# A change to a kernel

A Trainium2 kernel in raw Bass for eight cores. Each change is traced through the code before it is run; then its result is given, and at the end why.

## The inputs

From the reference program:

~~~python
D_MODEL = 1024
BATCH = 8
SEQ = 2048
DEPTH = 4
DEC_BATCH = 128
DEC_SEQ = 8
PAST_LEN = 16384
PAGE_SIZE = 128
E_MIX = 2 * D_MODEL
HEAD_DIM = 128
W_A = 6 * HEAD_DIM
W_B = 4 * HEAD_DIM
W_C = E_MIX - W_A - W_B
N_HEADS_A = W_A // HEAD_DIM
CHUNK = 128
POOL_WINDOWS = (2, 4, 8, 16)
N_POOL_GROUPS = len(POOL_WINDOWS)
POOL_GW = W_B // N_POOL_GROUPS
POOL_BUF = max(POOL_WINDOWS) - 1
CONV_W = 3
CONV_BUF = CONV_W - 1
EPS = 1e-6
IN_WIDTHS = (W_A, W_A, W_A, W_B, W_B, W_C, W_C, W_C, W_C)
IN_TOTAL = sum(IN_WIDTHS)
IN_SPLITS = tuple(int(s) for s in np.cumsum(IN_WIDTHS)[:-1])
kernel_name = "hymba_style_gmlp_pool_shortconv_decode_step"
def setup_inputs(seed: int = 0) -> dict:
    key = jax.random.key(seed)
    ks = jax.random.split(key, 16)
    f = jnp.float32
    nrm = lambda k, s: jax.random.normal(k, s, dtype=f)
    return {
        "x_prompt": nrm(ks[0], (BATCH, SEQ, D_MODEL)),
        "x_sample": nrm(ks[1], (DEC_BATCH, DEC_SEQ, D_MODEL)),
        "state_pool": nrm(ks[2], (DEPTH, DEC_BATCH, POOL_BUF, W_B)),
        "state_conv": nrm(ks[3], (DEPTH, DEC_BATCH, CONV_BUF, W_C)) * 0.5,
        "pre_norm_g": 1.0 + 0.05 * nrm(ks[4], (DEPTH, D_MODEL)),
        "w_in": nrm(ks[5], (DEPTH, D_MODEL, IN_TOTAL)) * D_MODEL ** -0.5,
        "v_norm_g": 1.0 + 0.05 * nrm(ks[6], (DEPTH, W_A)),
        "w_spatial": nrm(ks[7], (DEPTH, N_HEADS_A, CHUNK, CHUNK)) * CHUNK ** -0.5,
        "b_spatial": 1.0 + 0.1 * nrm(ks[8], (DEPTH, N_HEADS_A, CHUNK)),
        "w_pool_group": nrm(ks[9], (DEPTH, N_POOL_GROUPS, POOL_GW, POOL_GW)) * POOL_GW ** -0.5,
        "pool_scale": 1.0 + 0.1 * nrm(ks[10], (DEPTH, W_B)),
        "conv_w": nrm(ks[11], (DEPTH, CONV_W, W_C)) * CONV_W ** -0.5,
        "w_out": nrm(ks[12], (DEPTH, E_MIX, D_MODEL)) * E_MIX ** -0.5,
        "post_norm_g": 1.0 + 0.05 * nrm(ks[13], (DEPTH, D_MODEL)),
    }
~~~

## The kernel

This version passes the check below. Parts that the changes do not touch are left out, as marked.

~~~python
import numpy as np
from contextlib import ExitStack
import concourse.bass as bass
import concourse.mybir as mybir
from concourse.bass_utils import run_bass_kernel_spmd
F32 = mybir.dt.float32
BF16 = mybir.dt.bfloat16
AF = mybir.ActivationFunctionType
ALU = mybir.AluOpType
DEPTH = 4
D = 1024
SEQ = 2048
NCORE = 8
SB = 16
ST = 8
WA, WB, WC = 768, 512, 768
EPS = 1e-6
OFF_U, OFF_V, OFF_ZA, OFF_P, OFF_ZB, OFF_XC, OFF_BG, OFF_CG, OFF_ZC = (
    0, 768, 1536, 2304, 2816, 3328, 4096, 4864, 5632)
POOL_W = (2, 4, 8, 16)
HB = 15
NT = 17
NTOK = NT * 128
CHUNKS = [(0, 512), (512, 512), (1024, 512), (1536, 512), (2048, 128)]
NCH = 5
# ... lines 26 to 32 stand in the diff
    cols = []
    for gi in GI_ORDER:
        cols += [("p", gi, OFF_P + gi * 128), ("zb", gi, OFF_ZB + gi * 128)]
    for h in range(6):
        cols += [("za", h, OFF_ZA + h * 128), ("u", h, OFF_U + h * 128)]
    for c in range(6):
        cols += [("zc", c, OFF_ZC + c * 128), ("cg", c, OFF_CG + c * 128),
                 ("xc", c, OFF_XC + c * 128), ("bg", c, OFF_BG + c * 128)]
    return cols
TILE_COLS = tile_columns()
def host_consts():
# ... lines 44 to 48 left out
    for gi, w in enumerate(POOL_W):
        fac[:, gi, :] = w / np.minimum(np.arange(16) + 1, w)
    return cb.reshape(128, 256), np.ascontiguousarray(fac.reshape(128, 64))
class Res:
    __slots__ = ("w", "r")
    def __init__(self):
        self.w = None
        self.r = {}
# ... lines 57 to 70 left out
def toks_of(rs):
    out = []
    for r in rs:
        if r.w is not None:
            out.append(r.w)
        out.extend(r.r.values())
    return out
def emit(q, fn, reads=(), writes=(), dsem=None, extra=()):
    deps = {}
    def add(tok):
        if tok is None:
            return
        s, v = tok
        k = id(s)
        if k in SHARED:
            v = SHARED[k].count
        if k not in deps or deps[k][1] < v:
            deps[k] = (s, v)
    for r in reads:
        add(r.w)
    for w in writes:
        add(w.w)
        for tok in w.r.values():
            add(tok)
    for tok in extra:
        add(tok)
    for k, (s, v) in deps.items():
        if q.is_pe and s is q.sem:
            continue
        if q.waited.get(k, 0) >= v:
            continue
        q.h.wait_ge(s, v)
        q.waited[k] = v
    ins = fn(q.h)
    if dsem is not None:
        dsem.count += 16
        ins.then_inc(dsem.sem, 16)
        tok = (dsem.sem, dsem.count)
    else:
        q.count += 1
        ins.then_inc(q.sem, 1)
        tok = (q.sem, q.count)
    for w in writes:
        w.w = tok
        w.r = {}
    for r in reads:
        k = id(tok[0])
        if k not in r.r or r.r[k][1] < tok[1]:
            r.r[k] = tok
    return tok
def build_nc():
    nc = bass.Bass("TRN2", target_bir_lowering=False)
    def din(name, shape):
        return nc.dram_tensor(name, list(shape), F32, kind="ExternalInput").ap()
    def dout(name, shape):
        return nc.dram_tensor(name, list(shape), F32, kind="ExternalOutput").ap()
    x_in = din("x_in", [NT, 128, D])
    sp_in = din("sp_in", [DEPTH, 128, 4 * SB * 23])
# ... lines 129 to 135 left out
    w_sp = din("w_sp", [DEPTH, 128, 768])
    w_spd = din("w_spd", [DEPTH, 128, 768])
    w_pg = din("w_pg", [DEPTH, 128, 512])
# ... lines 139 to 141 left out
    cstb_d = din("cstb", [128, 256])
    fac_d = din("fac", [128, 64])
    y_o = dout("y_o", [NT, 128, D])
    nsp_p = dout("nsp_p", [DEPTH, 128, 4 * HB])
    nsc_p = dout("nsc_p", [DEPTH, 128, 12])
    nsp_s = dout("nsp_s", [DEPTH, 128, 4 * SB * 23])
    nsc_s = dout("nsc_s", [DEPTH, 128, 6 * SB * 10])
    vs_o = dout("vs_o", [DEPTH, 128, WA])
    x_mid = nc.dram_tensor("x_mid", [NT, 128, D], F32, kind="Internal").ap()
    with ExitStack() as es:
        E = es.enter_context
        def sb(name, shape, dt):
            return E(nc.sbuf_tensor("sb_" + name, list(shape), dt))
        PE = Q(nc.tensor, E(nc.semaphore("s_pe")), is_pe=True)
        ACT = Q(nc.scalar, E(nc.semaphore("s_act")))
        DVE = Q(nc.vector, E(nc.semaphore("s_dve")))
        POOL = Q(nc.gpsimd, E(nc.semaphore("s_pool")))
        SP = Q(nc.sync, E(nc.semaphore("s_sp")))
        all_dsems = []
        def mk_dsem(name, shared=False):
            d = DSem(E(nc.semaphore(name)), shared)
            all_dsems.append(d)
            return d
        ps = E(nc.psum_tensor("ps", [128, 4096], F32))
        bank_res = [Res() for _ in range(8)]
# ... lines 167 to 172 stand in the diff
        stp = sb("stp", [128, 4, HB], F32)
        stc = sb("stc", [128, 6, 2], F32)
        wmt = sb("wmt", [128, 6, 128], BF16)
        bdt = sb("bdt", [128, 6, 128], BF16)
        wpg = sb("wpg", [128, 4, 128], BF16)
        pre_bc = sb("pre_bc", [128, D], F32)
        post_bc = sb("post_bc", [128, D], F32)
# ... lines 180 to 209 stand in the diff
        d_wout = [mk_dsem(f"d_wo{i}") for i in range(16)]
# ... lines 211 to 218 stand in the diff
                p += 1
            if p + n > 8:
                p = 0
            st["bank"] = p + n
            return p
        def alloc_ar(n=1):
            p = st["ar"]
            if p + n > NAR or p < st["lo"]:
                p = st["lo"]
            st["ar"] = p + n
            return p
        def alloc_stat():
            p = st["stat"]
            st["stat"] = (p + 1) % 8
            return p
        def bank(b, n=512):
            return ps[:, 512 * b:512 * b + n]
        def s16(ap):
            return ap.rearrange("p (s k) -> p s k", k=ST)
        slot_res = [Res() for _ in range(NSLOT)]
        slot_owner = [None] * NSLOT
# ... lines 240 to 246 stand in the diff
            a = pending[0]
            n = a.n
            pos = ring_pos[0]
            if pos + n > NSLOT:
                if any(slot_owner[s] is not None for s in range(pos, NSLOT)):
                    return False
                pos = 0
            if any(slot_owner[s] is not None for s in range(pos, pos + n)):
                return False
            pending.pop(0)
            a.slots = list(range(pos, pos + n))
            a.res = [slot_res[s] for s in a.slots]
            for s in a.slots:
                slot_owner[s] = a
            ring_pos[0] = pos + n
            flat = ring[:, pos * 1024:(pos + n) * 1024]
            a.ap = flat.rearrange("p (k e) -> p k e", k=8)
            if n == 1:
                emit(POOL, lambda g: g.dma_start(out=flat, in_=a.src), writes=a.res, dsem=d_ring[pos])
# ... lines 266 to 272 stand in the diff
                     writes=[r], dsem=d_wv[k], extra=ex)
                a.kres.append(r)
            return True
        def pump():
            while ring_try():
                pass
        def release(a):
            for s in a.slots:
                slot_owner[s] = None
            pump()
        def need(a):
            while not hasattr(a, "slots"):
                assert ring_try(), "weight ring deadlock"
            return a
        W = []
# ... lines 288 to 299 left out
        def act(out, in_, func, reads, writes, scale=1.0, accum=None):
            kw = {}
            if accum is not None:
                kw["accum_out"] = accum
            return emit(ACT, lambda a: a.activation(out=out, in_=in_, func=func, scale=scale, **kw),
                        reads=reads, writes=writes)
        def tt(out, in0, in1, op, reads, writes):
            return emit(DVE, lambda v: v.tensor_tensor(out=out, in0=in0, in1=in1, op=op),
                        reads=reads, writes=writes)
        def stt(out, in0, scalar, in1, op0, op1, reads, writes):
            return emit(DVE, lambda v: v.scalar_tensor_tensor(out=out, in0=in0, scalar=scalar, in1=in1,
                                                              op0=op0, op1=op1),
                        reads=reads, writes=writes)
        def sp_dma(out, in_, reads, writes, dsem):
            return emit(SP, lambda s_: s_.dma_start(out=out, in_=in_), reads=reads, writes=writes, dsem=dsem)
        def pool_dma(out, in_, writes, dsem):
            return emit(POOL, lambda g: g.dma_start(out=out, in_=in_), writes=writes, dsem=dsem)
        def rstd(si):
            col = stats[:, si:si + 1]
            emit(POOL, lambda g: g.tensor_scalar(out=col, in0=col, scalar1=EPS, scalar2=None, op0=ALU.add),
                 reads=[R_stat[si]], writes=[R_stat[si]])
# ... lines 321 to 425 stand in the diff
                        if ci == 0:
                            emit(DVE, lambda v: v.memset(cur[:, 0:16], 0.0), writes=rc)
                        else:
                            prv = pbuf[(ci - 1) % 2]
                            act(cur[:, 0:16], prv[:, 512:528], AF.Copy, reads=[R_pc[(ci - 1) % 2]], writes=rc)
                        act(cur[:, 16:528], bank(b), AF.Copy, reads=[bank_res[b]], writes=rc)
# ... lines 432 to 438 stand in the diff
                            ini = 0.0 if ci == 0 else ar[:, prevS[0], 511:512]
                            rds = rc + ([] if ci == 0 else [R_ar[prevS[0]]])
                            emit(DVE, lambda v: v.tensor_tensor_scan(
                                out=S, data0=cur[:, 16:528], data1=cur[:, 16 - w:528 - w], initial=ini,
# ... lines 443 to 450 stand in the diff
                    else:
                        P = psmp[:, gi]
                        rs = [R["samp"]]
# ... lines 454 to 489 stand in the diff
                wz, wu = need(W[l][("za", h)]), need(W[l][("u", h)])
# ... lines 491 to 514 stand in the diff
                    if ci < 4:
                        bia = bb.unsqueeze(1).to_broadcast([128, nj, 128])
                        tt(so.rearrange("p (n t) -> p n t", t=128), bank(b, n).rearrange("p (n t) -> p n t", t=128),
                           bia, ALU.add, [bank_res[b], R["vb"]], [R_ar[sbb]])
# ... lines 519 to 550 stand in the diff
                        rc = [R_pc[ci % 2]]
                        rd = R_pc if ci % 2 else rc
                        if ci == 0:
                            emit(DVE, lambda v: v.memset(cxb[:, 0:2], 0.0), writes=[R_pc[0]])
                        elif ci == 2:
                            emit(DVE, lambda v: v.tensor_copy(cxb[:, 0:2], cxb[:, 1024:1026]), reads=[R_pc[1]],
                                 writes=[R_pc[0]])
                        tt(cxb[:, o + 2:o + 514], bank(b), ar[:, cg, :], ALU.mult, [bank_res[b], R_ar[cg]], rc)
                        taps = [cxb[:, o + i:o + i + 512] for i in range(3)]
                        yv = ar[:, y, :]
                        if ci == 3:
                            emit(DVE, lambda v: v.tensor_copy(stc[:, c, :], cxb[:, 1024:1026]), reads=rc,
                                 writes=[R["stc"]])
                    else:
                        rd = rc = [R["samp"]]
                        X = csmp[:, c]
                        tt(X[:, :, 2:10], s16(bank(b, n)), s16(ar[:, cg, 0:n]), ALU.mult, [bank_res[b], R_ar[cg]], rc)
                        taps = [X[:, :, i:i + 8] for i in range(3)]
                        yv = s16(ar[:, y, 0:n])
                    emit(ACT, lambda a_: a_.activation(out=yv, in_=taps[0], func=AF.Copy, scale=cw[:, 0:1]),
                         reads=list(rd) + [R["convw"]], writes=[R_ar[y]])
                    for t_ in (1, 2):
# ... lines 573 to 666 stand in the diff
            if l == 0:
                mask_small()
            a_stage(l)
            if not last:
                load_spatial(l + 1)
                load_vb(v_g[l + 1])
# ... lines 673 to 690 stand in the diff
_CACHE = {}
def kernel(x_prompt, x_sample, state_pool, state_conv, pre_norm_g, w_in, v_norm_g,
           w_spatial, b_spatial, w_pool_group, pool_scale, conv_w, w_out, post_norm_g):
    f = lambda a: np.ascontiguousarray(np.asarray(a, dtype=np.float32))
    x_prompt, x_sample, state_pool, state_conv = map(f, (x_prompt, x_sample, state_pool, state_conv))
    pre_norm_g, w_in, v_norm_g, w_spatial, b_spatial = map(f, (pre_norm_g, w_in, v_norm_g, w_spatial, b_spatial))
# ... lines 697 to 700 left out
    L = DEPTH
    cstb, fac = host_consts()
    bc = lambda a: np.ascontiguousarray(np.broadcast_to(a[:, None, :], (L, 128, a.shape[1])))
    wk = w_in.reshape(L, 8, 128, -1)
    w_v = f(wk[:, :, :, OFF_V:OFF_V + WA].transpose(0, 2, 1, 3)).reshape(L, 128, 8 * WA)
    w_t = np.empty((L, len(TILE_COLS), 128, 8, 128), np.float32)
    for i, (_, _, c0) in enumerate(TILE_COLS):
        w_t[:, i] = wk[:, :, :, c0:c0 + 128].transpose(0, 2, 1, 3)
    w_t = w_t.reshape(L, len(TILE_COLS), 128, 1024)
    w_sp = f(w_spatial.transpose(0, 3, 1, 2)).reshape(L, 128, 768)
    w_spd = np.zeros((L, SB, ST, 6, SB, ST), np.float32)
    for s in range(SB):
        w_spd[:, s, :, :, s, :] = w_spatial[:, :, :ST, :ST].transpose(0, 3, 1, 2)
    w_spd = w_spd.reshape(L, 128, 768)
# ... lines 715 to 733 left out
    res = run_bass_kernel_spmd(nc, in_maps, core_ids=list(range(NCORE)))
    rs = res.results
# ... lines 736 to 739 left out
    nsp_p = np.stack([a.transpose(0, 3, 2, 1).reshape(L, HB, WB) for a in g("nsp_p", (L, 128, 4, HB))], axis=1)
    nsc_p = np.stack([a.transpose(0, 3, 2, 1).reshape(L, 2, WC) for a in g("nsc_p", (L, 128, 6, 2))], axis=1)
# ... lines 742 to 746 left out
    return tuple(np.ascontiguousarray(a.astype(np.float32)) for a in (y_p, y_s, nsp_p, nsc_p, nsp_s, nsc_s, vs))
~~~

## The check

Each version is built for the chip and then run in the instruction-level simulator with its race detector on. The run must end, and the outputs must be finite and agree with the reference within bounds. A version can fail by a data race, a semaphore race, a deadlock, NaN or inf, wrong values, a read of memory that it has not written, or a refusal by the build. The simulator fills memory that was never written with NaN and refuses most reads of bytes that still belong to an earlier tile.

## Change 1, to the kernel above

~~~diff
--- before.py
+++ after.py
@@ -26,7 +26,9 @@
 GI_ORDER = (3, 2, 1, 0)
 NSLOT = 8
 NAR = 12
-NHB = 3
+NHB = 4
+OUT_ORDER = (16,) + tuple(range(16))
+VLAG = 3
 PW = 16 + 512
 CW = 2 + 1024
 def tile_columns():
@@ -167,6 +169,7 @@
         cstb = sb("cstb", [128, 2, 128], BF16)
         fac = sb("fac", [128, 4, 16], F32)
         neghalf = sb("neghalf", [128, 1], F32)
+        warm = sb("warm", [128, 1], F32)
         pscale = sb("pscale", [128, DEPTH * 4], F32)
         convw = sb("convw", [128, DEPTH * 6 * 3], F32)
         stats = sb("stats", [128, 8], F32)
@@ -180,30 +183,44 @@
         vb_bc = sb("vb_bc", [128, WA], F32)
         samp = sb("samp", [128, 4 * SB * 23], F32)
         pcx = sb("pcx", [128, max(2 * PW, CW)], F32)
-        hbuf = sb("hbuf", [128, NHB, D], BF16)
-        hT = sb("hT", [128, 8, NTOK], BF16)
-        mix = sb("mix", [128, 16, NTOK], BF16)
+        hbuf = sb("hbuf", [128, NHB - 1, D], BF16)
+        big = sb("big", [128, 24, NTOK], BF16)
         wout = sb("wout", [128, 16, D], BF16)
         ring = sb("ring", [128, NSLOT * 1024], BF16)
         ar = sb("ar", [128, NAR, 512], F32)
-        vn = mix[:, 10:16, :].rearrange("p k t -> p (k t)").rearrange("p (j c) -> p j c", c=WA)
         psmp = samp[:].rearrange("p (g s k) -> p g s k", g=4, s=SB)
         csmp = samp[:, 0:6 * SB * 10].rearrange("p (c s k) -> p c s k", c=6, s=SB)
         pbuf = [pcx[:, i * PW:(i + 1) * PW] for i in range(2)]
         cxb = pcx[:, 0:CW]
         R = {n: Res() for n in (
             "cstb", "fac", "neghalf", "pscale", "convw", "wmt", "bdt", "wpg", "pre", "post", "vb",
-            "samp", "stp", "stc")}
+            "samp", "stp", "stc", "warm")}
         R_pc = [Res(), Res()]
-        R_hb = [Res() for _ in range(NHB)]
-        R_hT = [Res() for _ in range(NT)]
-        R_mix = [[Res() for _ in range(NCH)] for _ in range(16)]
-        R_vn = [Res() for _ in range(NT)]
+        R_hb = [Res() for _ in range(NHB - 1)] + [R["samp"]]
+        hbs_ap = [hbuf[:, i, :] for i in range(NHB - 1)] + [samp[:, 0:D // 2].bitcast(BF16)]
+        R_big = [[Res() for _ in range(NT)] for _ in range(24)]
         R_ar = [Res() for _ in range(NAR)]
         R_stat = [Res() for _ in range(8)]
         R_xd = [Res() for _ in range(NT)]
         R_wout = [Res() for _ in range(16)]
-        mixc_res = [R_mix[10 + c][i] for c in range(6) for i in range(NCH)]
+        def h0(l):
+            return 8 * (l % 2)
+        def mslot(l, k):
+            return 8 - h0(l) + k if k < 8 else (14 + k if k < 10 else 6 + k)
+        def tiles_of(c0, n):
+            return range(c0 // 128, (c0 + n) // 128)
+        def hT_res(l, c0, n):
+            return [R_big[h0(l) + k][j] for k in range(8) for j in tiles_of(c0, n)]
+        def mix_res(l, k, c0, n):
+            return [R_big[mslot(l, k)][j] for j in tiles_of(c0, n)]
+        def mix_ap(l, k, c0, n):
+            return big[:, mslot(l, k), c0:c0 + n]
+        def vn_ap(j):
+            return big[:, 16:22, j * 128:(j + 1) * 128]
+        def vn_res(j):
+            return [R_big[16 + h][j] for h in range(6)]
+        def h6(ap):
+            return ap.rearrange("p (h c) -> p h c", c=128)
         d_c = {n: mk_dsem("d_" + n) for n in (
             "cstb", "fac", "pscale", "convw", "wmt", "bdt", "wpg", "pre", "post", "vb", "samp")}
         d_ar = [mk_dsem(f"d_ar{i}") for i in range(NAR)]
@@ -211,8 +228,11 @@
         d_ring = [mk_dsem(f"d_r{i}") for i in range(NSLOT)]
         d_wv = [mk_dsem(f"d_wv{i}") for i in range(8)]
         d_xst = [mk_dsem(f"d_x{j}") for j in range(NT)]
+        d_tr = [mk_dsem(f"d_t{i}") for i in range(NHB)]
+        d_x0 = [mk_dsem(f"d_x0{i}") for i in range(8)]
+        d_last = [mk_dsem(f"d_l{i}") for i in range(2)]
         d_out = mk_dsem("d_out", True)
-        st = {"bank": 0, "ar": 0, "stat": 0, "lo": 0}
+        st = {"bank": 0, "ar": 0, "stat": 0, "lo": 0, "hb": 0}
         def alloc_banks(n=1):
             p = st["bank"]
             if n == 2 and p % 2 == 1:
@@ -240,7 +260,7 @@
         ring_pos = [0]
         pending = []
         class WT:
-            pass
+            gate = []
         def ring_try():
             if not pending:
                 return False
@@ -266,7 +286,7 @@
                 return True
             a.ap = flat.rearrange("p (k e) -> p k e", k=8)
             a.kres = []
-            ex = toks_of(a.res)
+            ex = toks_of(a.res) + a.gate
             for k in range(8):
                 r = Res()
                 emit(POOL, lambda g: g.dma_start(out=flat[:, k * WA:(k + 1) * WA], in_=a.src[:, k * WA:(k + 1) * WA]),
@@ -321,105 +341,108 @@
             emit(POOL, lambda g: g.tensor_tensor(out=col, in0=col, in1=neghalf[:], op=ALU.pow),
                  reads=[R_stat[si], R["neghalf"]], writes=[R_stat[si]])
             return col
-        def mm8(b, wa, c0, n):
+        def mm8(l, b, wa, c0, n):
             def f(pe):
                 for k in range(8):
-                    ins = pe.matmul(bank(b, n), lhsT=wa.ap[:, k, :], rhs=hT[:, k, c0:c0 + n],
+                    ins = pe.matmul(bank(b, n), lhsT=wa.ap[:, k, :], rhs=big[:, h0(l) + k, c0:c0 + n],
                                     start=(k == 0), stop=(k == 7))
                 return ins
-            emit(PE, f, reads=[R_hT[c0 // 128 + i] for i in range(n // 128)] + wa.res, writes=[bank_res[b]])
+            emit(PE, f, reads=hT_res(l, c0, n) + wa.res, writes=[bank_res[b]])
         xbufs = {}
-        def load_x(l, j):
-            p = (j % 4) * 2
-            xbufs[j] = p
-            src = x_in[j] if l == 0 else x_mid[j]
-            ap = ar[:, p:p + 2, :].rearrange("p a b -> p (a b)")
-            sp_dma(ap, src, [R_xd[j]], [R_ar[p], R_ar[p + 1]], d_ar[p])
-        def xap(j):
-            p = xbufs[j]
-            return ar[:, p:p + 2, :].rearrange("p a b -> p (a b)"), [R_ar[p], R_ar[p + 1]]
-        def norm_sq(j):
-            x, rx = xap(j)
+        def flat2(t):
+            return t.rearrange("p a b -> p (a b)")
+        def ar_buf(p):
+            return flat2(ar[:, p:p + 2, :]), [R_ar[p], R_ar[p + 1]], d_ar[p]
+        def load_x(l, j, buf, gate=()):
+            xbufs[j] = buf
+            ap, res, ds = buf
+            emit(SP, lambda s_: s_.dma_start(out=ap, in_=x_in[j] if l == 0 else x_mid[j]),
+                 reads=[R_xd[j]], writes=res, dsem=ds, extra=gate)
+        def rstd(si):
+            col = stats[:, si:si + 1]
+            emit(POOL, lambda g: g.tensor_scalar(out=col, in0=col, scalar1=EPS, scalar2=None, op0=ALU.add),
+                 reads=[R_stat[si]], writes=[R_stat[si]])
+            emit(POOL, lambda g: g.tensor_tensor(out=col, in0=col, in1=neghalf[:], op=ALU.pow),
+                 reads=[R_stat[si], R["neghalf"]], writes=[R_stat[si]])
+            return col
+        def norm(j):
+            x, rx, _ = xbufs[j]
             si = alloc_stat()
-            hb = j % NHB
-            act(hbuf[:, hb, :], x, AF.Square, reads=rx, writes=[R_hb[hb], R_stat[si]],
+            hb = st["hb"] = (st["hb"] + 1) % NHB
+            act(hbs_ap[hb], x, AF.Square, reads=rx, writes=[R_hb[hb], R_stat[si]],
                 scale=float(D) ** -0.5, accum=stats[:, si:si + 1])
             rstd(si)
-            return si
-        def norm_h(j, si):
-            x, rx = xap(j)
-            hb = j % NHB
-            stt(hbuf[:, hb, :], x, stats[:, si:si + 1], pre_bc[:], ALU.mult, ALU.mult,
+            stt(hbs_ap[hb], x, stats[:, si:si + 1], pre_bc[:], ALU.mult, ALU.mult,
                 reads=rx + [R_stat[si], R["pre"]], writes=[R_hb[hb]])
-        def t_job(j):
-            hb = j % NHB
-            b = alloc_banks()
+            return hb
+        def t_dma(l, j, hb):
+            s0 = h0(l)
+            emit(SP, lambda s_: s_.dma_start_transpose(out=big[:, s0:s0 + 8, j * 128:(j + 1) * 128],
+                                                       in_=hbs_ap[hb]),
+                 reads=[R_hb[hb]], writes=hT_res(l, j * 128, 128), dsem=d_tr[hb])
+        def t_pe(l, j, hb, b):
             pb = bank(b).bitcast(BF16)
             def tr(pe):
                 for k in range(8):
-                    ins = pe.transpose(out=pb[:, k * 128:(k + 1) * 128], in_=hbuf[:, hb, k * 128:(k + 1) * 128],
+                    ins = pe.transpose(out=pb[:, k * 128:(k + 1) * 128], in_=hbs_ap[hb][:, k * 128:(k + 1) * 128],
                                        identity=cstb[:, 0, :])
                 return ins
             emit(PE, tr, reads=[R_hb[hb], R["cstb"]], writes=[bank_res[b]])
-            act(hT[:, :, j * 128:(j + 1) * 128], pb.rearrange("p (k t) -> p k t", k=8), AF.Copy,
-                reads=[bank_res[b]], writes=[R_hT[j]])
-        def v_job(l, j):
-            b = alloc_banks(2)
+            s0 = h0(l)
+            src = pb.rearrange("p (k t) -> p k t", k=8)
+            act(big[:, s0:s0 + 8, j * 128:(j + 1) * 128], src, AF.Copy,
+                reads=[bank_res[b]], writes=hT_res(l, j * 128, 128))
+        def v_mm(l, j, b, ks=range(8)):
             wv = W[l]["v"]
-            br = [bank_res[b], bank_res[b + 1]]
-            def vmm(pe, ks):
+            s0 = h0(l)
+            def f(pe):
                 for k in ks:
                     for (c0, n, bo) in ((0, 512, 0), (512, 256, 1)):
-                        ins = pe.matmul(ps[:, 512 * (b + bo):512 * (b + bo) + n],
-                                        lhsT=hT[:, k, j * 128:(j + 1) * 128], rhs=wv.ap[:, k, c0:c0 + n],
-                                        start=(k == 0), stop=(k == 7))
+                        ins = pe.matmul(bank(b + bo, n), lhsT=big[:, s0 + k, j * 128:(j + 1) * 128],
+                                        rhs=wv.ap[:, k, c0:c0 + n], start=(k == 0), stop=(k == 7))
                 return ins
-            if j == 0:
-                for k in range(8):
-                    emit(PE, lambda pe: vmm(pe, (k,)), reads=[R_hT[j], wv.kres[k]] + wv.res, writes=br)
-            else:
-                emit(PE, lambda pe: vmm(pe, range(8)), reads=[R_hT[j]] + wv.kres + wv.res, writes=br)
-            vps = ps[:, 512 * b:512 * b + WA]
+            emit(PE, f, reads=hT_res(l, j * 128, 128) + [wv.kres[k] for k in ks] + wv.res,
+                 writes=[bank_res[b], bank_res[b + 1]])
+        def v_ew(l, j, b):
+            br = [bank_res[b], bank_res[b + 1]]
+            vps = h6(ps[:, 512 * b:512 * b + WA])
             si = alloc_stat()
-            ju = 8 + j % 2
-            act(ar[:, ju, :].bitcast(BF16)[:, 0:WA], vps, AF.Square, reads=br, writes=[R_ar[ju], R_stat[si]],
+            act(vn_ap(j), vps, AF.Square, reads=br, writes=vn_res(j) + [R_stat[si]],
                 scale=float(WA) ** -0.5, accum=stats[:, si:si + 1])
             rs = rstd(si)
-            ex = toks_of(mixc_res) if j == 0 else []
+            vb3 = h6(vb_bc[:])
             if j == NT - 1:
-                sv = 10
-                sap = ar[:, sv:sv + 2, :].rearrange("p a b -> p (a b)")[:, 0:WA]
-                stt(sap, vps, rs, vb_bc[:], ALU.mult, ALU.mult,
-                    reads=br + [R_stat[si], R["vb"]], writes=[R_ar[sv], R_ar[sv + 1]])
-                sp_dma(vs_o[l], sap, [R_ar[sv], R_ar[sv + 1]], [], d_out)
-                emit(DVE, lambda v: v.tensor_copy(vn[:, j, :], sap), reads=[R_ar[sv], R_ar[sv + 1]],
-                     writes=[R_vn[j]])
+                sap = pcx[:, 0:WA]
+                stt(h6(sap), vps, rs, vb3, ALU.mult, ALU.mult, reads=br + [R_stat[si], R["vb"]], writes=R_pc)
+                sp_dma(vs_o[l], sap, R_pc, [], d_out)
+                emit(DVE, lambda v: v.tensor_copy(vn_ap(j), h6(sap)), reads=R_pc, writes=vn_res(j))
             else:
-                emit(DVE, lambda v: v.scalar_tensor_tensor(out=vn[:, j, :], in0=vps, scalar=rs, in1=vb_bc[:],
-                                                           op0=ALU.mult, op1=ALU.mult),
-                     reads=br + [R_stat[si], R["vb"]], writes=[R_vn[j]], extra=ex)
+                stt(vn_ap(j), vps, rs, vb3, ALU.mult, ALU.mult, reads=br + [R_stat[si], R["vb"]], writes=vn_res(j))
         def load_vb(src):
             sp_dma(vb_bc[:], src, [], [R["vb"]], d_c["vb"])
         def load_wpg(l):
-            pool_dma(wpg[:].rearrange("p a b -> p (a b)"), w_pg[l], [R["wpg"]], d_c["wpg"])
+            pool_dma(flat2(wpg[:]), w_pg[l], [R["wpg"]], d_c["wpg"])
         def load_spatial(l):
-            pool_dma(wmt[:].rearrange("p a b -> p (a b)"), w_sp[l], [R["wmt"]], d_c["wmt"])
-            pool_dma(bdt[:].rearrange("p a b -> p (a b)"), w_spd[l], [R["bdt"]], d_c["bdt"])
+            pool_dma(flat2(wmt[:]), w_sp[l], [R["wmt"]], d_c["wmt"])
+            pool_dma(flat2(bdt[:]), w_spd[l], [R["bdt"]], d_c["bdt"])
         def mask_small():
             m = cstb[:, 1, :].unsqueeze(1).to_broadcast([128, 6, 128])
             tt(wmt[:], wmt[:], m, ALU.mult, [R["wmt"], R["cstb"]], [R["wmt"]])
             tt(bdt[:], bdt[:], m, ALU.mult, [R["bdt"], R["cstb"]], [R["bdt"]])
         def wout_piece(l, k):
             pool_dma(wout[:, k, :], w_out[l, k * 128:(k + 1) * 128, :], [R_wout[k]], d_wout[k])
-        def b_stage(l):
+        def b_stage(l, between):
             prevS = [None]
             for gi in GI_ORDER:
                 w = POOL_W[gi]
                 wp, wz = need(W[l][("p", gi)]), need(W[l][("zb", gi)])
-                for ci, (c0, n) in enumerate(CHUNKS):
-                    b = alloc_banks()
-                    mm8(b, wp, c0, n)
-                    dd = mix[:, 6 + gi, c0:c0 + n]
+                order = (0, 1, 2, 4, 3) if between else range(NCH)
+                for pos, ci in enumerate(order):
+                    c0, n = CHUNKS[ci]
+                    b = alloc_banks()
+                    mm8(l, b, wp, c0, n)
+                    dd = mix_ap(l, 6 + gi, c0, n)
+                    rdd = mix_res(l, 6 + gi, c0, n)
                     if ci < 4:
                         cur = pbuf[ci % 2]
                         rc = [R_pc[ci % 2]]
@@ -432,7 +455,7 @@
                         if gi == 0:
                             if ci == 0:
                                 act(cur[:, 15:16], cur[:, 16:17], AF.Copy, reads=rc, writes=rc)
-                            tt(dd, cur[:, 15:527], cur[:, 16:528], ALU.subtract, rc, [R_mix[6 + gi][ci]])
+                            tt(dd, cur[:, 15:527], cur[:, 16:528], ALU.subtract, rc, rdd)
                         else:
                             s = alloc_ar()
                             S = ar[:, s, :]
@@ -443,8 +466,7 @@
                                 op0=ALU.add, op1=ALU.subtract), reads=rds, writes=[R_ar[s]])
                             if ci == 0:
                                 tt(S[:, 0:16], S[:, 0:16], fac[:, gi, :], ALU.mult, [R_ar[s], R["fac"]], [R_ar[s]])
-                            stt(dd, cur[:, 16:528], float(-w), S, ALU.mult, ALU.add, rc + [R_ar[s]],
-                                [R_mix[6 + gi][ci]])
+                            stt(dd, cur[:, 16:528], float(-w), S, ALU.mult, ALU.add, rc + [R_ar[s]], rdd)
                             prevS[0] = s
                         if ci == 3:
                             act(stp[:, gi, :], cur[:, 528 - HB:528], AF.Copy, reads=rc, writes=[R["stp"]])
@@ -454,36 +476,38 @@
                         act(P[:, :, HB:23], s16(bank(b, n)), AF.Copy, reads=[bank_res[b]], writes=rs)
                         d3 = s16(dd)
                         if gi == 0:
-                            tt(d3, P[:, :, HB - 1:22], P[:, :, HB:23], ALU.subtract, rs, [R_mix[6 + gi][ci]])
+                            tt(d3, P[:, :, HB - 1:22], P[:, :, HB:23], ALU.subtract, rs, rdd)
                         else:
-                            src, rsrc, lead, step = P, rs, HB, 1
+                            src, rsrc, step = P, rs, 1
                             while step < w:
                                 q = alloc_ar()
-                                nl = HB if step * 2 > 15 else lead - step
+                                while q == prevS[0]:
+                                    q = alloc_ar()
                                 ln = (w - 2 * step) + ST
                                 o = ar[:, q, 0:SB * ln].rearrange("p (s k) -> p s k", k=ln)
-                                tot = ln + step
-                                base = src.shape[2] - tot
-                                tt(o, src[:, :, base + step:base + tot], src[:, :, base:base + ln], ALU.add,
+                                base = src.shape[2] - (ln + step)
+                                tt(o, src[:, :, base + step:base + step + ln], src[:, :, base:base + ln], ALU.add,
                                    rsrc, [R_ar[q]])
                                 src, rsrc, step = o, [R_ar[q]], step * 2
-                            stt(d3, P[:, :, HB:23], float(-w), src, ALU.mult, ALU.add, rs + rsrc,
-                                [R_mix[6 + gi][ci]])
+                            stt(d3, P[:, :, HB:23], float(-w), src, ALU.mult, ALU.add, rs + rsrc, rdd)
+                    if between and pos in between:
+                        between.pop(pos)()
+                between = {}
                 for ci, (c0, n) in enumerate(CHUNKS):
                     b = alloc_banks()
-                    mm8(b, wz, c0, n)
+                    mm8(l, b, wz, c0, n)
                     gz = alloc_ar()
                     act(ar[:, gz, 0:n], bank(b, n), AF.Silu, reads=[bank_res[b]], writes=[R_ar[gz]])
                     b = alloc_banks()
-                    dd = mix[:, 6 + gi, c0:c0 + n]
-                    rm = R_mix[6 + gi][ci]
+                    dd = mix_ap(l, 6 + gi, c0, n)
+                    rm = mix_res(l, 6 + gi, c0, n)
                     emit(PE, lambda pe: pe.matmul(bank(b, n), lhsT=wpg[:, gi, :], rhs=dd, start=True, stop=True),
-                         reads=[rm, R["wpg"]], writes=[bank_res[b]])
+                         reads=rm + [R["wpg"]], writes=[bank_res[b]])
                     stt(dd, bank(b, n), pscale[:, l * 4 + gi:l * 4 + gi + 1], ar[:, gz, 0:n], ALU.mult, ALU.mult,
-                        reads=[bank_res[b], R_ar[gz], R["pscale"]], writes=[rm])
+                        reads=[bank_res[b], R_ar[gz], R["pscale"]], writes=rm)
                 release(wp)
                 release(wz)
-            sp_dma(nsp_p[l], stp[:].rearrange("p a b -> p (a b)"), [R["stp"]], [], d_out)
+            sp_dma(nsp_p[l], flat2(stp[:]), [R["stp"]], [], d_out)
             sp_dma(nsp_s[l], samp[:], [R["samp"]], [], d_out)
         def a_stage(l):
             for h in range(6):
@@ -491,24 +515,23 @@
                 bb = vb_bc[:, h * 128:(h + 1) * 128]
                 for ci, (c0, n) in enumerate(CHUNKS):
                     b = alloc_banks()
-                    mm8(b, wz, c0, n)
+                    mm8(l, b, wz, c0, n)
                     ga = alloc_ar()
                     act(ar[:, ga, 0:n], bank(b, n), AF.Silu, reads=[bank_res[b]], writes=[R_ar[ga]])
                     b = alloc_banks()
-                    mm8(b, wu, c0, n)
+                    mm8(l, b, wu, c0, n)
                     t1 = alloc_ar()
                     tt(ar[:, t1, 0:n], bank(b, n), ar[:, ga, 0:n], ALU.mult, [bank_res[b], R_ar[ga]], [R_ar[t1]])
                     b = alloc_banks()
-                    j0 = c0 // 128
                     nj = n // 128
                     wsrc = wmt if ci < 4 else bdt
                     def f(pe):
                         for jj in range(nj):
                             ins = pe.matmul(ps[:, 512 * b + jj * 128:512 * b + (jj + 1) * 128],
-                                            lhsT=vn[:, j0 + jj, h * 128:(h + 1) * 128], rhs=wsrc[:, h, :],
-                                            start=True, stop=True)
+                                            lhsT=big[:, 16 + h, c0 + jj * 128:c0 + (jj + 1) * 128],
+                                            rhs=wsrc[:, h, :], start=True, stop=True)
                         return ins
-                    emit(PE, f, reads=[R_vn[j0 + jj] for jj in range(nj)] + [R["wmt"], R["bdt"]],
+                    emit(PE, f, reads=[R_big[16 + h][j] for j in tiles_of(c0, n)] + [R["wmt"], R["bdt"]],
                          writes=[bank_res[b]])
                     sbb = alloc_ar()
                     so = ar[:, sbb, 0:n]
@@ -519,32 +542,33 @@
                     else:
                         bia = bb[:, 0:ST].unsqueeze(1).to_broadcast([128, SB, ST])
                         tt(s16(so), s16(bank(b, n)), bia, ALU.add, [bank_res[b], R["vb"]], [R_ar[sbb]])
-                    tt(mix[:, h, c0:c0 + n], so, ar[:, t1, 0:n], ALU.mult, [R_ar[sbb], R_ar[t1]], [R_mix[h][ci]])
+                    tt(mix_ap(l, h, c0, n), so, ar[:, t1, 0:n], ALU.mult, [R_ar[sbb], R_ar[t1]],
+                       mix_res(l, h, c0, n))
                 release(wz)
                 release(wu)
         def c_stage(l):
-            vn_t = toks_of(R_vn)
             for c in range(6):
                 wz, wc, wx, wb = (need(W[l][(nm, c)]) for nm in ("zc", "cg", "xc", "bg"))
                 if c == 3 and l + 1 < DEPTH:
                     mask_small()
                 if c == 5:
                     st["lo"] = 4
-                    load_x(l, 0)
-                    load_x(l, 1)
+                    load_x(l, OUT_ORDER[0], ar_buf(0))
+                    load_x(l, OUT_ORDER[1], ar_buf(2))
                 lc = l * 6 + c
                 cw = convw[:, lc * 3:lc * 3 + 3]
-                for ci, (c0, n) in enumerate(CHUNKS):
-                    b = alloc_banks()
-                    mm8(b, wz, c0, n)
+                for ci in (4, 0, 1, 2, 3):
+                    c0, n = CHUNKS[ci]
+                    b = alloc_banks()
+                    mm8(l, b, wz, c0, n)
                     gc = alloc_ar()
                     act(ar[:, gc, 0:n], bank(b, n), AF.Silu, reads=[bank_res[b]], writes=[R_ar[gc]])
                     b = alloc_banks()
-                    mm8(b, wc, c0, n)
+                    mm8(l, b, wc, c0, n)
                     cg = alloc_ar()
                     act(ar[:, cg, 0:n], bank(b, n), AF.Copy, reads=[bank_res[b]], writes=[R_ar[cg]])
                     b = alloc_banks()
-                    mm8(b, wx, c0, n)
+                    mm8(l, b, wx, c0, n)
                     y = alloc_ar()
                     if ci < 4:
                         o = (ci % 2) * 512
@@ -573,94 +597,134 @@
                         stt(yv, taps[t_], cw[:, t_:t_ + 1], yv, ALU.mult, ALU.add,
                             list(rd) + [R["convw"], R_ar[y]], [R_ar[y]])
                     b = alloc_banks()
-                    mm8(b, wb, c0, n)
+                    mm8(l, b, wb, c0, n)
                     g = ar[:, gc, 0:n]
                     tt(g, bank(b, n), g, ALU.mult, [bank_res[b], R_ar[gc]], [R_ar[gc]])
-                    emit(DVE, lambda v: v.tensor_tensor(out=mix[:, 10 + c, c0:c0 + n], in0=ar[:, y, 0:n], in1=g,
-                                                        op=ALU.mult),
-                         reads=[R_ar[y], R_ar[gc]], writes=[R_mix[10 + c][ci]], extra=vn_t)
+                    tt(mix_ap(l, 10 + c, c0, n), ar[:, y, 0:n], g, ALU.mult, [R_ar[y], R_ar[gc]],
+                       mix_res(l, 10 + c, c0, n))
                 for a in (wz, wc, wx, wb):
                     release(a)
                 for k in range(c * 4, min(16, c * 4 + 4)):
                     wout_piece(l, k)
             st["lo"] = 0
-            sp_dma(nsc_p[l], stc[:].rearrange("p a b -> p (a b)"), [R["stc"]], [], d_out)
+            sp_dma(nsc_p[l], flat2(stc[:]), [R["stc"]], [], d_out)
             sp_dma(nsc_s[l], samp[:, 0:6 * SB * 10], [R["samp"]], [], d_out)
-        def out_mm(j):
-            ci = min(j // 4, 4)
-            b = alloc_banks(2)
+        def out_mm(l, j, b, halves=(0, 1)):
             def f(pe):
                 for k in range(16):
-                    for half in range(2):
-                        ins = pe.matmul(bank(b + half), lhsT=mix[:, k, j * 128:(j + 1) * 128],
+                    for half in halves:
+                        ins = pe.matmul(bank(b + half), lhsT=mix_ap(l, k, j * 128, 128),
                                         rhs=wout[:, k, half * 512:(half + 1) * 512],
                                         start=(k == 0), stop=(k == 15))
                 return ins
-            emit(PE, f, reads=[R_mix[k][ci] for k in range(16)] + R_wout, writes=[bank_res[b], bank_res[b + 1]])
-            return b
-        def out_ew(l, j, b):
+            emit(PE, f, reads=[R_big[mslot(l, k)][j] for k in range(16)] + R_wout,
+                 writes=[bank_res[b + h] for h in halves])
+        def tm_of(i):
+            t = 8 + (i % 2) * 2
+            return ar[:, t:t + 2, :], [R_ar[t], R_ar[t + 1]]
+        def out_ew(l, j, i, b):
             br = [bank_res[b], bank_res[b + 1]]
             ops_ = ps[:, 512 * b:512 * b + D]
             si = alloc_stat()
-            tm = 8 + (j % 2) * 2
-            rt = [R_ar[tm], R_ar[tm + 1]]
-            tmap = ar[:, tm:tm + 2, :].rearrange("p a b -> p (a b)")
-            act(ar[:, tm, :].bitcast(BF16), ops_, AF.Square, reads=br, writes=rt + [R_stat[si]],
+            tm, rt = tm_of(i)
+            act(tm[:, 0, :].bitcast(BF16), ops_, AF.Square, reads=br, writes=rt + [R_stat[si]],
                 scale=float(D) ** -0.5, accum=stats[:, si:si + 1])
             rs = rstd(si)
-            stt(tmap, ops_, rs, post_bc[:], ALU.mult, ALU.mult, reads=br + [R_stat[si], R["post"]], writes=rt)
-            x, rx = xap(j)
-            tt(x, x, tmap, ALU.add, rx + rt, rx)
+            stt(flat2(tm), ops_, rs, post_bc[:], ALU.mult, ALU.mult, reads=br + [R_stat[si], R["post"]], writes=rt)
+            x, rx, _ = xbufs[j]
+            tt(x, x, flat2(tm), ALU.add, rx + rt, rx)
             sp_dma((y_o if l == DEPTH - 1 else x_mid)[j], x, rx, [R_xd[j]], d_xst[j])
-        AHEAD = 3
-        pool_dma(cstb[:].rearrange("p a b -> p (a b)"), cstb_d, [R["cstb"]], d_c["cstb"])
+        def out_last(l, j, i, b):
+            x, rx, _ = xbufs[j]
+            tm, rt = tm_of(i)
+            cols = [alloc_stat() for _ in range(2)]
+            for half in range(2):
+                out_mm(l, j, b, (half,))
+            for half in range(2):
+                src = bank(b + half)
+                si = cols[half]
+                act(hbuf[:, half, 0:512], src, AF.Square, reads=[bank_res[b + half]],
+                    writes=[R_hb[half], R_stat[si]], scale=float(D) ** -0.5, accum=stats[:, si:si + 1])
+                if half == 0:
+                    emit(POOL, lambda g: g.tensor_scalar(out=stats[:, si:si + 1], in0=stats[:, si:si + 1],
+                                                         scalar1=EPS, scalar2=None, op0=ALU.add),
+                         reads=[R_stat[si]], writes=[R_stat[si]])
+            s0, s1 = (stats[:, si:si + 1] for si in cols)
+            r0, r1 = (R_stat[si] for si in cols)
+            emit(POOL, lambda g: g.tensor_tensor(out=s0, in0=s0, in1=s1, op=ALU.add), reads=[r0, r1], writes=[r0])
+            emit(POOL, lambda g: g.tensor_tensor(out=s0, in0=s0, in1=neghalf[:], op=ALU.pow),
+                 reads=[r0, R["neghalf"]], writes=[r0])
+            for half in range(2):
+                tt(tm[:, half, :], bank(b + half), post_bc[:, half * 512:(half + 1) * 512], ALU.mult,
+                   [bank_res[b + half], R["post"]], [rt[half]])
+            for half in range(2):
+                xh = x[:, half * 512:(half + 1) * 512]
+                stt(xh, tm[:, half, :], s0, xh, ALU.mult, ALU.add, [rt[half], r0, rx[half]], [rx[half]])
+                sp_dma(y_o[j][:, half * 512:(half + 1) * 512], xh, [rx[half]], [], d_last[half])
+        pool_dma(flat2(cstb[:]), cstb_d, [R["cstb"]], d_c["cstb"])
         emit(POOL, lambda g: g.memset(neghalf[:], -0.5), writes=[R["neghalf"]])
-        load_x(0, 0)
+        act(warm[:], neghalf[:], AF.Silu, reads=[R["neghalf"]], writes=[R["warm"]])
+        woutf = flat2(wout[:]).bitcast(F32)
+        bufs0 = [ar_buf(2 * i) for i in range(4)]
+        bufs0 += [(woutf[:, i * D:(i + 1) * D], [R_wout[2 * i], R_wout[2 * i + 1]], d_x0[i]) for i in range(8)]
+        load_x(0, 0, bufs0[0])
         sp_dma(pre_bc[:], pre_g[0], [], [R["pre"]], d_c["pre"])
-        load_x(0, 1)
+        load_x(0, 1, bufs0[1])
+        load_x(0, 2, bufs0[2])
+        load_x(0, 3, bufs0[3])
+        pending[0].gate = [R_ar[0].w]
         ring_try()
         load_vb(v_g[0])
-        load_x(0, 2)
-        load_x(0, 3)
-        for j in range(AHEAD):
-            norm_h(j, norm_sq(j))
-            if j < 2:
-                t_job(j)
-            if j + 4 < NT:
-                load_x(0, j + 4)
+        wv0 = W[0]["v"].kres
+        for j in range(4, 12):
+            load_x(0, j, bufs0[j], [wv0[min(7, j)].w])
+        for j in range(3):
+            t_pe(0, j, norm(j), 6 + j % 2)
+            if j == 1:
+                for k in range(2):
+                    for jj in range(2):
+                        v_mm(0, jj, 2 * jj, (k,))
+        hb3 = norm(3)
+        for k in range(2):
+            v_mm(0, 2, 4, (k,))
+        for k in (2, 3):
+            for jj in range(3):
+                v_mm(0, jj, 2 * jj, (k,))
+        t_pe(0, 3, hb3, 7)
+        for k in (4, 5, 6, 7):
+            for jj in range(3):
+                v_mm(0, jj, 2 * jj, (k,))
+        AHEAD = 4
+        for j in range(4, 3 + AHEAD):
+            t_dma(0, j, norm(j))
+        for jj in range(3):
+            v_ew(0, jj, 2 * jj)
         sp_dma(pscale[:], pscale_d, [], [R["pscale"]], d_c["pscale"])
         sp_dma(fac[:], fac_d.rearrange("p (a b) -> p a b", a=4), [], [R["fac"]], d_c["fac"])
         sp_dma(convw[:], convw_d, [], [R["convw"]], d_c["convw"])
-        pump()
         load_wpg(0)
         load_spatial(0)
-        psv = pscale[:].rearrange("p (l g) -> p l g", g=4)
-        for j in range(NT):
+        st["bank"] = 0
+        for j in range(3, NT):
             i = j + AHEAD
             if i < NT:
-                norm_h(i, norm_sq(i))
-                if i + 4 < NT:
-                    load_x(0, i + 4)
-            v_job(0, j)
-            if j + 2 < NT:
-                t_job(j + 2)
+                if i >= 12:
+                    load_x(0, i, bufs0[i - 12])
+                t_dma(0, i, norm(i))
+            b = alloc_banks(2)
+            v_mm(0, j, b)
+            v_ew(0, j, b)
+        release(W[0]["v"])
+        psv = pscale[:].rearrange("p (l g) -> p l g", g=4)
         for gi, w in enumerate(POOL_W):
             emit(DVE, lambda v: v.tensor_scalar(out=psv[:, :, gi], in0=psv[:, :, gi], scalar1=1.0 / w, scalar2=None,
                                                 op0=ALU.mult), reads=[R["pscale"]], writes=[R["pscale"]])
+        between = {}
         for l in range(DEPTH):
             last = l == DEPTH - 1
-            if l > 0:
-                need(W[l]["v"])
-                for j in range(NT):
-                    v_job(l, j)
-                    if j == 1:
-                        t_job(NT - 2)
-                    if j == 3:
-                        t_job(NT - 1)
-            release(W[l]["v"])
+            sp_dma(samp[:], sp_in[l], [], [R["samp"]], d_c["samp"])
+            b_stage(l, between)
             load_vb(b_sp[l])
-            sp_dma(samp[:], sp_in[l], [], [R["samp"]], d_c["samp"])
-            b_stage(l)
             if not last:
                 load_wpg(l + 1)
             sp_dma(samp[:, 0:6 * SB * 10], sc_in[l], [], [R["samp"]], d_c["samp"])
@@ -673,18 +737,38 @@
                 sp_dma(pre_bc[:], pre_g[l + 1], [], [R["pre"]], d_c["pre"])
             sp_dma(post_bc[:], post_g[l], [], [R["post"]], d_c["post"])
             c_stage(l)
-            for j in range(NT):
-                b = out_mm(j)
-                if j + 2 < NT:
-                    load_x(l, j + 2)
-                if not last and j >= 1:
-                    norm_h(j - 1, norm_sq(j - 1))
-                if not last and j >= 2:
-                    t_job(j - 2)
-                out_ew(l, j, b)
+            def vjob(j, l=l):
+                b = alloc_banks(2)
+                v_mm(l + 1, j, b)
+                v_ew(l + 1, j, b)
+            for i, j in enumerate(OUT_ORDER):
+                if i + 2 < NT:
+                    load_x(l, OUT_ORDER[i + 2], ar_buf(((i + 2) % 4) * 2))
+                b = alloc_banks(2)
+                if last and i == NT - 1:
+                    out_last(l, j, i, b)
+                    continue
+                out_mm(l, j, b)
+                vj = None if last or i < VLAG else OUT_ORDER[i - VLAG]
+                if vj is not None:
+                    if i == VLAG:
+                        need(W[l + 1]["v"])
+                    bv = alloc_banks(2)
+                    v_mm(l + 1, vj, bv)
+                out_ew(l, j, i, b)
+                if vj is not None:
+                    v_ew(l + 1, vj, bv)
+                if not last:
+                    t_dma(l + 1, j, norm(j))
             if not last:
-                norm_h(NT - 1, norm_sq(NT - 1))
-        for dsm in d_xst + [d_out]:
+                tail = OUT_ORDER[NT - VLAG:]
+                vjob(tail[0])
+                def fin(j=tail[2], l=l):
+                    vjob(j)
+                    release(W[l + 1]["v"])
+                between = {1: lambda j=tail[1]: vjob(j), 3: fin}
+            st["ar"] = 2
+        for dsm in d_xst + d_last + [d_out]:
             if dsm.count:
                 nc.sync.wait_ge(dsm.sem, dsm.count)
     return nc
~~~

### Trace

1. The diff, hunk by hunk.
- Constants: `NHB` 3→4, `OUT_ORDER` (16,0..15), `VLAG = 3`.
- `warm` [128,1].
- `hT` and `mix` merge into `big` [128,24,NTOK]; the fourth h buffer is `samp[:, 0:512].bitcast(BF16)`; `R_big[24][17]`; `h0`, `mslot`, `vn_ap`.
- New semaphores `d_tr` (4), `d_x0` (8), `d_last` (2); `WT.gate` joins the wv waits.
- `norm` fuses both norm steps; `t_dma` is a DMA transpose on SP; `t_pe`; `v_mm`/`v_ew` split, sample v goes through `pcx`.
- `b_stage`: chunk order (0,1,2,4,3) and `between` jobs.
- `a_stage`: `lhsT` from `big[:, 16 + h]`.
- `c_stage`: order (4,0,1,2,3), `vn_t` removed.
- `out_mm` halves, `tm_of`, `out_last`.
- Prologue: x buffers in `ar` and in `woutf`, fixed banks.
- Layer loop: v jobs of layer l+1 run inside the out loop; `st["ar"] = 2`.

2. Space. `big` is 24×2176×2 = 104448 bytes, equal to `hT` 34816 plus `mix` 69632. `hbuf` keeps three rows. Growth is `warm` only. There are 14 more semaphores: 5+11+12+16+8+8+17+1+14 = 92 in the printed lines, under the 256 on the core, of which some are reserved.

3. Slots of `big`. Layer 0: hT 0..7, `mslot` k<8 gives 8..15, k=8,9 give 22,23, k=10..15 give 16..21. Layer 1: hT 8..15, mix k<8 in 0..7. `vn` is 16..21. Can `t_dma(l+1, j)` overwrite mix of layer l early? It writes `R_big[h0(l+1)+k][j]`, which `out_mm(l, j)` reads, and it is emitted later in the same trip, so it waits on the PE token. `v_ew(l+1, vj)` writes slots 16..21 of tile `OUT_ORDER[i-3]`, whose `out_mm` lies three trips back under the same Res. With `vn_t` gone, `c_stage` writes `R_big[16+c][j]`, whose readers include the `a_stage` matmul: that write-after-read is now tracked directly.

4. `vn` layout. `vn_ap(j)` is [token, h, channel] at `big[:, 16+h, j*128+c]`, and `a_stage` reads `big[:, 16 + h, c0 + jj*128 : ...]`, tile j of head h. The two agree. `h6(vps)` spans banks b and b+1, both in `br`.

5. `t_dma` legality. The Trainium skill, "DMA: Bandwidth & Descriptors", asks for HWDGE, an SBUF destination, a 2-byte dtype, partitions a multiple of 16 and 32-byte alignment. It is issued on SP, bf16, 128 partitions; the slot stride is 4352 bytes and the tile step 256, both multiples of 32. Every transpose comes from SP, one stream, so the two-stream corruption warning is not met. The element order for a 3-D `out` is something the Trainium skill does not say; this stays the open point.

6. `d_tr[hb]`. Two DMAs in flight on one semaphore? The next `t_dma` on `hb` follows a `norm` whose ACT write to `R_hb[hb]` waits for the earlier DMA's read token (16, then 32...), and SP waits on the `stt`. One is in flight per semaphore.

7. Prologue banks. `t_pe` uses 6,7,6 then 7; `v_mm` uses pairs 0/1, 2/3, 4/5. For each jj the k order is 0,1,2..7, with `start` at k=0, and no transpose enters banks 0..5. `v_mm(0,2,4)` follows `t_pe(0,2)`. After `st["bank"] = 0`, `v_mm(0,3,0)` writes `bank_res[0]` and waits for the ACT and DVE readers of `v_ew(0,0,0)`.

8. Prologue buffers. `woutf` has 8192 fp32 columns; buffer i covers bytes 4096i.., wout rows 2i and 2i+1, as the Res say. Tiles 4..11 use them; `wout_piece` later waits for their readers. Tiles 12..16 reload `bufs0[0..4]`, already normed; the loop i = 7..16 completes the norms. The gates: Pool waits on `d_ar[0]` = 16, issued by SP earlier; SP waits on `d_wv[4..7]`, and Pool issues those eight DMAs before its first `rstd`, so no cycle forms. The lines filling `W` and `pending` are left out.

9. `samp` as h buffer. `hb` rotates 1,2,3,0. When hb = 3, `norm` writes under `R["samp"]`, so it waits for the `nsc_s` store, and the next `sp_in` load waits for the transpose read. That load refills all 1472 columns before `b_stage` reads `psmp`. `sc_in` refills `csmp` before chunk 4 of `c_stage`.

10. `between`, layer ≥ 1, gi = 3. Positions 1 and 3 run `vjob(14)` and `fin` (tile 15); `vjob(13)` ran earlier, and the out loop covered 16, 0..12, so all 17 tiles are done. Chunk 3 comes last and its hT tiles 12..15 exist. Does the sample chunk clobber the scan carry? With `st["ar"] = 2`, S takes slots 2,3,4, the four sample steps take 5..8, and `while q == prevS[0]` guards it. Chunk 3 reads `pbuf[0]` from chunk 2, untouched by the sample path. `load_vb(b_sp[l])` now follows `b_stage`, after the last `v_ew` has read `v_g`. For gi = 2, `between = {}` restores the plain order.

11. Ring. Does holding `v` through gi = 3 block `need`? The wv copy spans 8×768 = 6144 elements, six slots, leaving two for p3 and zb3. Layer 0: v 0..5, then 44 singles from slot 6 end at slot 1, `ring_pos` = 2. Layer 1: v 2..7, p3 and zb3 at 0,1, then 42 singles from slot 2 end at 3. Layer 2: 4+6 > 8 wraps, v 0..5, p3/zb3 at 6,7. Layer 3 repeats layer 1. Every `need` finds room.

12. `pcx` for sample v. It is written at i = 3 under both `R_pc`, after the `c_stage` readers. `b_stage` zeroes `cur[:, 0:16]` after waiting on the `vs_o` store via `d_out`.

13. Out loop. x slots are 0,2,4,6 by i % 4, tm 8/10. The load at trip i replaces trip i−2's buffer, whose store and `norm` are registered readers. In `c_stage` c = 5, `lo = 4` keeps temporaries off slots 0..3. Banks b and bv come from consecutive pairs and both are consumed in the trip; three stat columns per trip rotate in eight.

14. `out_last`. Each half gives sum/D, `s0` + EPS + `s1`, then the power −0.5; x + (out·post)·rstd matches. ACT and DVE on one bank: the ACT Square is only a reader of `bank_res`, and so is the DVE `tt`. Is there an order between them? `tt` for half 0 reads `bank_res[b]`, `R["post"]` and writes `rt[0]`; `emit` adds only `r.w` for reads, the PE token, and `rt[0]` carries tokens of trip 14. It does not read `R_stat`. So after the half-0 matmul ACT and DVE both read bank b with no wait between them. In `out_ew` the `stt` reads `R_stat[si]`, which closes this; here that link is missing.

15. The Trainium skill, "PSUM — Partial Sum Buffer", states that two engines on one bank and quadrant collide even when both only read. Both accesses cover all 128 partitions of bank b, and again of bank b+1. Both wait on the same PE count, so they are released together.

16. Weighing. Slots, ring, semaphores and values close in steps 2 to 13; the 3-D transpose order of step 5 is undecided by the printed lines. The one fault shown is the unordered ScalarE and VectorE read of the same PSUM bank in `out_last`, on the last tile of layer 3, missing an edge on every schedule. The forecast is a PSUM bank conflict, with some chance that a read against a read goes unflagged.

Verdict before the run: it fails with a data race (chance of passing: 40 in 100).

### Result

The version failed with a data race.

~~~text
PsumBankConflict: PSUM bank conflict (core 0): DVE READ(ps) and the earlier Activation READ(ps) both use PSUM bank 0, partitions 0-31, and nothing orders them: the earlier instruction is Activation instruction #917 and engine DVE is only synchronized with Activation instructions through #916.
Prior Instruction I-21526 : ACT Activation out=[dt.bfloat16@sb_hbuf_set:[[3072, 128], [1, 512]], dt.float32@sb_stats_set+3:[[8, 128], [1, 1]]] in=[dt.float32@ps_set:[[4096, 128], [1, 512]], 0, 0.03125, 0] func=ActivationFunctionType.Square  update:S[s_act]++1
Current Instruction I-21539 : DVE TensorTensor out=[dt.float32@sb_ar_set+4096:[[6144, 128], [1, 512]]] in=[dt.float32@ps_set:[[4096, 128], [1, 512]], dt.float32@sb_post_bc_set:[[1024, 128], [1, 512]]] op=AluOpType.mult  update:S[s_dve]++1
~~~

## Trying a fix

Step 14 found this. ACT #917 is the half-0 Square of `out_last` (bank 0, into `hbuf`); I-21539 is its `tt` into `ar` slot 8, DVE synchronized only through #916. Both halves' `tt` need their Square's token; `R_hb[half]` holds it directly.

~~~diff
--- before.py
+++ after.py
@@ -657,5 +657,5 @@
             for half in range(2):
                 tt(tm[:, half, :], bank(b + half), post_bc[:, half * 512:(half + 1) * 512], ALU.mult,
-                   [bank_res[b + half], R["post"]], [rt[half]])
+                   [bank_res[b + half], R["post"], R_hb[half]], [rt[half]])
             for half in range(2):
                 xh = x[:, half * 512:(half + 1) * 512]
~~~

Each Square writes `R_hb[half]`, so reading it makes `emit` place a DVE wait on that Square's ACT count before the `tt` of the same bank. Both halves are covered, and no cycle forms, because neither Square depends on these `tt` calls. No semaphore or memory is added. The remaining risk is a fault in values that the conflict hid, above all the element order of the 3-D transpose output left open in step 5. Chance of passing: 87 in 100.

The patched version passed the check.

The run confirms that the conflict is gone and that the outputs agree with the reference; the patched version was not run on a chip. The patch cures the fault. It gives up only the overlap of each `tt` with its own bank's Square, which was the fault itself. Moving the `tt` calls onto `r0` would also order them, but behind the Pool power.

## Why change 1 failed

The PSUM page quoted in step 15 gives the deciding rule: two engines on one bank and quadrant collide even when both only read. Before the change `out_ew` served the last tile too, and its `stt` read `R_stat[si]`, which comes from ACT through `rstd`. On a chip, by that page, a collision raises status 1004 and gives wrong reads.

The trace in hindsight. The trace forecast a PSUM bank conflict, and the run showed one. Steps 14 and 15 decide the case and hold: the missing ACT-to-DVE edge and the rule. Step 2's 92 semaphores and its byte totals recount. Step 11 rested partly on left-out lines: the order in which `pending` is filled is not printed. The message settles step 16's doubt about reads against reads: the pair is flagged. The patched version differs only in the `tt` reads and passes, so step 5's 3-D transpose order is settled in the simulator only, and no second fault shows.

To carry over. When a change has ScalarE and VectorE both read one PSUM bank in the same quadrant, and the dependency tracker orders a read only against writers, check that the second reader waits for the first, directly or through a chain of waits. A rewrite that moves the statistic out of the VectorE op's operands can remove that wait.
